# A change to a kernel

A Trainium2 kernel in Tile. Each change is traced through the code before it is run; then its result is given, and at the end why.

## The inputs

From the reference program:

~~~python
D_MODEL = 1024
BATCH = 1
SEQ = 256
DEPTH = 2
CTX_LEN = 256
GRID_W = 64
CONV_DIM = 512
CONV_K = 31
NA_HEADS = 8
HEAD_DIM = 64
NA_DIM = NA_HEADS * HEAD_DIM
NA_KH_MAX = 8
NA_KW = 16
ROPE_THETA = 10000.0
FFN_DIM = 2816
FFN_CONV_K = 3
N_BRANCH = 2
EPS = 1e-6
GLU_END = 2 * CONV_DIM
QKV_END = GLU_END + 3 * NA_DIM
IN_DIM = QKV_END + N_BRANCH * D_MODEL
kernel_name = "hybrid_conformer_natten_dit_trunk"
_drawn_inputs = setup_inputs
def setup_inputs(seed: int = 0) -> dict:
    key = jax.random.key(seed)
    ks = jax.random.split(key, 24)
    n = jax.random.normal
    f32 = jnp.float32
    D = D_MODEL
    return {
        "x": n(ks[0], (BATCH, SEQ, D), f32),
        "c": n(ks[1], (BATCH, D), f32),
        "ctx": n(ks[2], (BATCH, CTX_LEN, D), f32),
        "c_ctx": n(ks[3], (D,), f32),
        "w_ada": n(ks[4], (DEPTH, D, 6 * D), f32) * (0.5 * D ** -0.5),
        "b_ada": n(ks[5], (DEPTH, 6 * D), f32) * 0.02,
        "norm1_g": 1.0 + 0.02 * n(ks[6], (DEPTH, D), f32),
        "w_in": n(ks[7], (DEPTH, D, IN_DIM), f32) * D ** -0.5,
        "conv_dw": n(ks[8], (DEPTH, CONV_K, CONV_DIM), f32) * CONV_K ** -0.5,
        "conv_dw_b": n(ks[9], (DEPTH, CONV_DIM), f32) * 0.02,
        "conv_ln_g": 1.0 + 0.02 * n(ks[10], (DEPTH, CONV_DIM), f32),
        "conv_ln_b": n(ks[11], (DEPTH, CONV_DIM), f32) * 0.02,
        "w_conv_out": n(ks[12], (DEPTH, CONV_DIM, D), f32) * CONV_DIM ** -0.5,
        "na_rpb": n(ks[13], (DEPTH, NA_HEADS, 2 * NA_KH_MAX - 1, 2 * NA_KW - 1), f32) * 0.1,
        "w_na_out": n(ks[14], (DEPTH, NA_DIM, D), f32) * NA_DIM ** -0.5,
        "w_out": n(ks[15], (DEPTH, D, D), f32) * D ** -0.5,
        "norm2_g": 1.0 + 0.02 * n(ks[16], (DEPTH, D), f32),
        "w_up": n(ks[17], (DEPTH, D, 2 * FFN_DIM), f32) * D ** -0.5,
        "ffn_dw": n(ks[18], (DEPTH, FFN_CONV_K, 2 * FFN_DIM), f32) * FFN_CONV_K ** -0.5,
        "ffn_dw_b": n(ks[19], (DEPTH, 2 * FFN_DIM), f32) * 0.02,
        "w_down": n(ks[20], (DEPTH, FFN_DIM, D), f32) * FFN_DIM ** -0.5,
        "final_norm_g": 1.0 + 0.02 * n(ks[21], (D,), f32),
    }
def setup_inputs(seed=0):
    import zlib
    import numpy as np
    out = dict(_drawn_inputs(seed))
    spreads = {}
    factors = {'norm1_g': 8.0,
     'conv_dw_b': 8.0,
     'conv_ln_g': 8.0,
     'conv_ln_b': 8.0,
     'na_rpb': 8.0,
     'norm2_g': 6.84,
     'ffn_dw_b': 7.105,
     'final_norm_g': 2.748}
    for name, (base, spread) in spreads.items():
        noise = np.random.default_rng([zlib.crc32(name.encode()), seed]).standard_normal(out[name].shape)
        drawn = base * np.exp(spread * noise) if base else spread * noise
        out[name] = jnp.asarray(drawn.astype(out[name].dtype))
    for name, factor in factors.items():
        out[name] = (out[name] * factor).astype(out[name].dtype)
    return out
~~~

## The kernel

This version passes the check below. Parts that the changes do not touch are left out, as marked.

~~~python
from contextlib import ExitStack
import concourse.bass as bass
import concourse.tile as tile
from concourse import mybir
from concourse._compat import with_exitstack
from concourse.masks import make_identity
F32 = mybir.dt.float32
F32R = mybir.dt.float32r
BF16 = mybir.dt.bfloat16
AF = mybir.ActivationFunctionType
ALU = mybir.AluOpType
AX = mybir.AxisListType
P = 128
D = 1024
KD = D // P
DEPTH = 2
S = 256
GW = 64
HEADS = 8
HD = 64
CONV = 512
KC = CONV // P
TAPS = 31
PAD = TAPS // 2
FFN = 2816
KF = FFN // P
EPS = 1e-6
MASKED = -1.0e30
UW = 1024
LAT, CTX = slice(0, S), slice(S, 2 * S)
BADA, N1G, DW, DWB, LNG, LNB, N2G, FDW, FDB, NPAR = 0, 48, 56, 180, 184, 188, 192, 200, 332, 376
U_GLU0, U_V, U_IN, U_NA, U_CO, U_WO, U_UP, U_DN = 0, 2, 6, 36, 40, 44, 52, 96
NU = 118
T_GLU, T_Q, T_K, T_GATE = 0, 6, 10, 14
SWAP16 = [(i + 16) % 32 for i in range(32)]
@with_exitstack
def trunk(ctx: ExitStack, tc: tile.TileContext, xt, cvec, crow, wall, wada, params, bias_t, rope_t, out):
    nc = tc.nc
    pe, act, dve, pool, sp = nc.tensor, nc.scalar, nc.vector, nc.gpsimd, nc.sync
    PS = bass.MemoryType.PSUM
    cp = ctx.enter_context(tc.tile_pool(name="const", bufs=1))
    xp = ctx.enter_context(tc.tile_pool(name="x", bufs=1))
    wp = ctx.enter_context(tc.tile_pool(name="w", bufs=1))
    hp = ctx.enter_context(tc.tile_pool(name="h", bufs=1))
    tp = ctx.enter_context(tc.tile_pool(name="tmp", bufs=1))
    psp = ctx.enter_context(tc.tile_pool(name="ps", bufs=1, space=PS))
    uid = [0]
    def nm(s):
        uid[0] += 1
        return f"{s}_{uid[0]}"
    BANKS = {"main": 4, "sc": 2, "pt": 1, "po": 1}
    def psum(tag="main"):
        return psp.tile([P, 512], F32, tag=tag, bufs=BANKS[tag], name=nm(tag))
    def tmp(w=512):
        return tp.tile([P, w], F32, tag="t", bufs=5, name=nm("t"))
    def small(shape, tag, bufs=2):
        return tp.tile(shape, F32, tag=tag, bufs=bufs, name=nm(tag))
    def sl(w, i):
        return w[:, i * P : (i + 1) * P]
    side = []
    def add_side(gen):
        side.append(gen)
    def slot():
        for g in list(side):
            try:
                next(g)
            except StopIteration:
                side.remove(g)
    def whole(g):
        while True:
            try:
                next(g)
            except StopIteration as e:
                return e.value
    def finish(g):
        for _ in g:
            pass
        if g in side:
            side.remove(g)
    start = ExitStack()
    ea0 = start.enter_context(tc.tile_pool(name="ea0", bufs=1))
    cv = cp.tile([P, KD, 2], F32, name="cv")
    act.dma_start(cv, cvec)
    par = cp.tile([P, DEPTH * NPAR + KD], F32, name="par")
    act.dma_start(par[:, :DW], params[:, :DW])
    ident = cp.tile([P, P], F32, name="ident")
    make_identity(nc, ident)
    one = cp.tile([P, 1], F32, name="one")
    dve.memset(one, 1.0)
    act.activation(small([P, 1], "wb", 4), one, AF.Silu)
    mhalf = cp.tile([P, 4], F32, name="mhalf")
    dve.memset(mhalf, -0.5)
    sil = ea0.tile([P, 2 * KD + 32], F32, name="sil")
    dve.memset(sil, 0.0)
    act.activation(sil[:, : 2 * KD], cv.rearrange("p k s -> p (k s)"), AF.Silu)
    warm = psum("sc")
    def busy(n):
        for _ in range(n):
            mm = pe.matmul(sl(warm, 0), ident, ident, start=True, stop=True)
        return mm
    queue = [busy(14)]
    def queued(f, *a):
        with tc.issue_after(queue[-1].ins):
            queue.append(f(*a))
    def pr(l, off, n):
        return par[:, l * NPAR + off : l * NPAR + off + n]
    lastdma = [None]
    def raw_unit(src, r=None):
        r = wp.tile([P, UW], F32, tag="raw", bufs=4, name=nm("raw")) if r is None else r
        lastdma[0] = sp.dma_start(r, src)
        return r
    def wparts(l, u, at=None, cuts=2):
        r = wp.tile([P, UW], F32, tag="raw", bufs=4, name=nm("raw"))
        hi = (at or wp).tile([P, UW], F32R, tag="whi", bufs=4, name=nm("whi"))
        lo = (at or wp).tile([P, UW], F32R, tag="wlo", bufs=4, name=nm("wlo"))
# ... lines 116 to 118 left out
        def split(c):
            act.copy(hi[:, c], r[:, c])
            dve.tensor_tensor(lo[:, c], r[:, c], hi[:, c].bitcast(F32), ALU.subtract)
        def more():
            for c in cs[1:]:
                split(c)
        split(cs[0])
        return (hi, lo), more
    def wunit(l, u, at=None, cuts=1):
        w, more = wparts(l, u, at, cuts)
        more()
        return w
    def cols(w, i):
        return sl(w[0], i), sl(w[1], i)
    def mm3(ps, w, xh, xl, start, stop):
        pe.matmul(ps, w[0], xh, start=start, stop=False)
        pe.matmul(ps, w[0], xl, start=False, stop=False)
        pe.matmul(ps, w[1], xh, start=False, stop=stop)
    def group(ps, ws, xh, xl, c):
        n = len(ws)
        for k in range(n):
            mm3(ps[:, c], ws[k], xh[k][:, c], xl[k][:, c], k == 0, k == n - 1)
            if k == n // 2 - 1 and c.stop - c.start > S:
                slot()
        slot()
        return ps
    def unit8(l, u, at=None):
        w = wunit(l, u, at)
        return [cols(w, i) for i in range(KD)]
    mods = [cp.tile([P, 6 * KD, 2], F32, name=f"mod{l}") for l in range(DEPTH)]
    def ada_half(ps, u, r):
        for g in range(4):
            mm = pe.matmul(
                ps[32 * g : 32 * g + 32, :S], sil[:, 8 * u + 2 * g : 8 * u + 2 * g + 32], r[:, g * S : (g + 1) * S],
                start=u == 0, stop=u == 1,
            )
        return mm
    def ada_products(l, j, bank, place=lambda: None):
        ps = psum(bank)
        for u in range(2):
            ada_half(ps, u, raw_unit(wada[l, 2 * j + u], place()))
        return ps
    lastev = [None]
    def ada_rows(ps):
        ev = tmp()[:, :S]
        lastev[0] = act.copy(ev, ps[:, :S])
        return ev
    def ada_sums(l, j, ev):
        n = slice(j, j + 9, 8) if l == 0 and j < 8 else slice(2 * j, 2 * j + 2)
        pt = psum("pt")
        for i in range(2):
            mm = pe.transpose(sl(pt, i), sl(ev, i), ident)
        m = mods[l][:, n, :]
        dve.tensor_reduce(m, pt[:, :S].rearrange("p (i g s) -> p i s g", i=2, g=4)[:, :, 0:2, :], AX.X, ALU.add)
        b = par[:, l * NPAR + BADA : l * NPAR + BADA + 6 * KD][:, n].unsqueeze(2).to_broadcast([P, 2, 2])
        dve.tensor_tensor(m, m, b, ALU.add)
        return mm
    def ada_all(chunks, rest=0):
        for l, j in chunks:
            ev = ada_rows(ada_products(l, j, "sc"))
            yield
            yield
            ada_sums(l, j, ev)
            for _ in range(rest):
                yield
    def across(pool_, s, **kw):
        t = pool_.tile([P, D], F32, name=nm("sb"), **kw)
        sp.dma_start(t, crow[s].partition_broadcast(P))
        with tc.issue_after(lastev[0].ins):
            act.activation(t, t, AF.Silu)
        return t
    pace = [1.0]
    def ada_dots(l, tiles, sb, place=lambda: None):
        left = 0
        for n in tiles:
            while left < len(sb):
                yield
                left += pace[0]
            left -= len(sb)
            r = raw_unit(wada[l, n], place())
            for s, v in enumerate(sb):
                dve.tensor_tensor_reduce(
                    tmp().bitcast(BF16), r, v, 1.0, pr(l, BADA + n, 1), ALU.mult, ALU.add, mods[l][:, n, s : s + 1]
                )
    def ada_now(j, place):
        ev = ada_rows(ada_products(0, j, "po", place))
        yield
        ada_sums(0, j, ev)
        gain(0, 1, N1G, j)
    def mod2(l, part, k):
        return mods[l][:, part * KD + k, :]
    def mod(l, part, k, s):
        return mod2(l, part, k)[:, s : s + 1]
    gains = {}
    def gain(l, part, off, k, ns=2):
        if (l, part) not in gains:
            gains[l, part] = cp.tile([P, KD, 2], F32, name=f"gain{l}_{part}")
        a = gains[l, part][:, k, :ns]
        g = pr(l, off + k, 1).to_broadcast([P, ns])
        dve.scalar_tensor_tensor(a, mod2(l, part, k)[:, :ns], 1.0, g, ALU.add, ALU.mult)
    x = [xp.tile([P, 2 * S], F32, name=f"x{k}") for k in range(KD)]
    class SumSq:
        def __init__(self, T, at, apart):
            self.T, self.n, self.apart = T, 0, apart
            self.acc = at
            self.parts = [self.acc]
        def add(self, src, last=False):
            T = self.T
            if self.n == 0:
                act.activation(self.acc[:, :T], src, AF.Square)
            elif last and T == S and self.apart:
                q = tmp()[:, :T]
                dve.tensor_tensor(q, src, src, ALU.mult)
                self.parts.append(q)
            else:
                q = tmp()[:, :T]
                act.activation(q, src, AF.Square)
                if last and self.apart:
                    self.parts.append(q)
                else:
                    dve.tensor_tensor(self.acc[:, :T], self.acc[:, :T], q, ALU.add)
            self.n += 1
    def sum_squares(n, T, apart=False):
        at = tp.tile([P, 512], F32, tag="ss", name=nm("ss"))
        return [SumSq(T, at[:, i * T : (i + 1) * T], apart) for i in range(n)]
    def rstd(ss, n, bank):
        nt = ss.T // P
        pt = psum("pt")
        for i, p in enumerate(ss.parts):
            for t in range(nt):
                pe.matmul(
                    pt[:, t : t + 1], sl(p, t), one, start=i == 0 and t == 0, stop=i == len(ss.parts) - 1,
                    skip_group_check=True,
                )
        return (yield from root(pt, nt, n, bank))
    def root(pt, nt, n, bank):
        red = small([P, nt], "red")
        mid = dve.tensor_scalar(red, pt[:, :nt], 1.0 / n, EPS, ALU.mult, ALU.add)
        rs = small([P, nt], "rs")
        pool.tensor_tensor(rs, red, mhalf[:, :nt], ALU.pow)
        yield mid
        yield
        pb = psum(bank)
        for t in range(nt):
            pe.transpose(sl(pb, t), rs[:, t : t + 1].to_broadcast([P, P]), ident)
        return pb
    def h_tiles():
        return [[hp.tile([P, 2 * S + 2], F32R, tag=f"h{i}{k}", name=nm("h")) for k in range(KD)] for i in range(2)]
    def modulated(l, pb, scale, shift, k, h, streams):
        hi, lo = h[0][k], h[1][k]
        y = tmp()
        for s in streams:
            c = slice(s * S, (s + 1) * S)
            o = (s - streams[0]) * S
            a, b = gains[l, scale][:, k, s : s + 1], mod(l, shift, k, s)
            dve.scalar_tensor_tensor(y[:, c], x[k][:, c], a, pb[:, o : o + S], ALU.mult, ALU.mult)
            high = act.activation(hi[:, c], y[:, c], AF.Identity, bias=b)
            low = dve.scalar_tensor_tensor(lo[:, c], y[:, c], b, hi[:, c].bitcast(F32), ALU.add, ALU.subtract)
        return high, low
    def norm(l, acc, scale, shift, goff, h, streams, rest=0):
        for _ in range(rest):
            yield
        pb = yield from rstd(acc, D, "po")
        for k in range(KD):
            if streams[0] == 0:
                gain(l, scale, goff, k, 1 if l == DEPTH - 1 and scale == 4 else 2)
        for k in range(KD):
            modulated(l, pb, scale, shift, k, h, streams)
            if k % 2:
                yield
    HALF = [slice(0, HD), slice(HD, P)]
    class Attention:
        def __init__(self, l, eb, T, V, oh, ol):
            self.l, self.eb, self.T, self.V, self.oh, self.ol = l, eb, T, V, oh, ol
            self.todo, self.soft, self.pv, self.n, self.at = [], [], [], 0, 0
            self.ctx, self.pairs, self.last = [], 0, None
        def pair(self, j, q, k, bt, last):
            self.pairs, self.last = self.pairs + 1, last
            self.todo.append((self.n, LAT, [(j, qt, q, k, bt) for qt in range(2)]))
            if self.T > S:
                self.ctx.append((j, None, q, k, None))
                if len(self.ctx) == 2:
                    self.todo.append((self.n, CTX, self.ctx))
                    self.ctx = []
        def busy(self):
            return self.todo or self.soft or self.pv
        def ahead(self, j):
            while any(it[0] <= j for _, _, its in self.todo for it in its):
                self.step(True)
        def run(self):
            while True:
                self.step()
                yield
        def step(self, now=False):
            self.n += 1
            since = self.n - self.at
            if not now and (since < (4 if self.todo else 3 if self.soft else 2) or not self.todo and self.pairs < 4):
                return
            if self.todo and not now and self.n - self.todo[0][0] < 2:
                return
            self.at = self.n
            pv, self.pv = self.pv, []
            soft, self.soft = self.soft, []
            for what, its, pps in soft:
                with tc.issue_after(self.last.ins), tc.issue_after(self.done.ins):
                    self.turn(what, its, pps)
            for work in pv:
                self.values(*work, "sc" if work[0] == CTX and not (soft or self.todo) else "po")
            if self.todo:
                _, what, its = self.todo.pop(0)
                outs = [self.products(it, [psum(t) for t in tags]) for it, tags in zip(its, (("sc", "sc"), ("pt", "main")))]
                self.soft.append((what, its, [(self.scores if what == LAT else self.ctx_scores)(it, o) for it, o in zip(its, outs)]))
        def product(self, out, q, k, c, d):
            for n, (a, b) in enumerate(((0, 0), (0, 1), (1, 0))):
                for o, r in zip(out, HALF):
                    pe.matmul(o, q[r, a, c], k[r, b, d], start=n == 0, stop=n == 2)
        def products(self, it, out):
            j, qt, q, k, bt = it
            if qt is not None:
                self.product(out, q, k, slice(qt * P, (qt + 1) * P), slice(0, 2 * S))
            else:
                for t in range(2):
                    self.product([ps[:, t * S : (t + 1) * S] for ps in out], q, k, slice(S + t * P, S + (t + 1) * P), CTX)
            return out
        def scores(self, it, out):
            qt, bt = it[1], it[-1]
            pps = []
            for i, ps in enumerate(out):
                mx = small([P, 1], "mx")
                p2, b2 = ps.rearrange("p (a k) -> p a k", a=2), bt[:, 2 * qt + i :: 4 - 2 * qt - i, :]
                dve.tensor_tensor_reduce(p2, p2, b2, -1.0, 3.0e38, ALU.add, ALU.min, mx)
                pp = self.eb.tile([P, 512], F32, tag="pp", bufs=4, name=nm("pp"))
                sm = small([P, 1], "sm")
                self.exp = act.activation(pp, ps, AF.Exp, bias=mx, scale=-1.0, accum_out=sm)
                ri = small([P, 1], "ri")
                dve.reciprocal(ri, sm)
                self.done = act.mul(pp, pp, ri)
                pps.append(pp)
            return pps
        def ctx_scores(self, it, out):
            pps = []
            for ps in out:
                mx = small([P, 2], "mx2")
                dve.tensor_reduce(mx, ps.rearrange("p (q k) -> p q k", q=2), AX.X, ALU.max, negate=True)
                pp = self.eb.tile([P, 512], F32, tag="pp", bufs=4, name=nm("pp"))
                sm = small([P, 2], "sm2")
                for t in range(2):
                    c = slice(t * S, (t + 1) * S)
                    self.exp = act.activation(pp[:, c], ps[:, c], AF.Exp, bias=mx[:, t : t + 1], accum_out=sm[:, t : t + 1])
                ri = small([P, 2], "ri2")
                dve.reciprocal(ri, sm)
                for t in range(2):
                    c = slice(t * S, (t + 1) * S)
                    self.done = act.mul(pp[:, c], pp[:, c], ri[:, t : t + 1])
                pps.append(pp)
            return pps
        def turn(self, what, its, pps):
            pts = [self.eb.tile([P, 4, S], F32, tag="pT", bufs=4, name=nm("pT")) for _ in range(2)]
            for n, tags in enumerate((("sc", "sc"), ("pt", "main"))):
                for i, pp in enumerate(pps[n]):
                    pt = psum(tags[i])
                    if what == LAT:
                        for kt in range(4):
                            pe.transpose(sl(pt, kt), sl(pp, kt), ident)
                        act.copy(pts[i][:, :, n * P : (n + 1) * P], pt.rearrange("p (k q) -> p k q", k=4))
                    else:
                        for t in range(2):
                            for kt in range(2):
                                pe.transpose(pt[:, kt * S + t * P : kt * S + (t + 1) * P], sl(pp, 2 * t + kt), ident)
                        act.copy(pts[i][:, 2 * n : 2 * n + 2, :], pt.rearrange("p (k q) -> p k q", k=2))
            js = [its[0][0]] if what == LAT else [it[0] for it in its]
            self.pv.append((what, js, pts))
        def values(self, what, js, pts, bank):
            po = psum(bank)
            kts = range(4) if what == LAT else range(2, 4)
            for n, j in enumerate(js):
                c = slice(n * S, (n + 1) * S)
                for kt in kts:
                    for i in range(2):
                        h = 2 * j + i
                        pe.matmul(
                            po[i * HD : (i + 1) * HD, c], self.V[kt][:, h * HD : (h + 1) * HD],
                            pts[i][:, 2 * n + kt - kts[0], :], start=kt == kts[0], stop=kt == kts[-1],
                        )
            for n, j in enumerate(js):
                c = slice(n * S, (n + 1) * S)
                act.copy(self.oh[j][:, what], po[:, c])
                dve.tensor_tensor(self.ol[j][:, what], po[:, c], self.oh[j][:, what].bitcast(F32), ALU.subtract)
    sums0 = psum("pt")
    def sum0(q, first, last):
        for t in range(4):
            mm = pe.matmul(sums0[:, t : t + 1], sl(q, t), one, start=first and t == 0, stop=last, skip_group_check=True)
        return mm
    ada0 = psum("po")
    for k in range(KD):
        sp.dma_start(x[k], xt[k])
        q = tmp()
        if k < KD - 1:
            act.activation(q, x[k], AF.Square)
        else:
            act.activation(q[:, LAT], x[k][:, LAT], AF.Square)
            dve.tensor_tensor(q[:, CTX], x[k][:, CTX], x[k][:, CTX], ALU.mult)
        if k >= KD - 2:
            queued(sum0, q, False, k == KD - 1)
        elif k % 2:
            dve.tensor_tensor(q, q, prev, ALU.add)
            queued(sum0, q, k == 1, False)
            queued(busy, 3)
        prev = q
        if k >= KD - 3 and k != KD - 2:
            ra = raw_unit(wada[0, k // (KD - 1)])
            if k < KD - 1:
                queued(ada_half, ada0, 0, ra)
    queued(ada_half, ada0, 1, ra)
    h1 = h_tiles()
    for l in range(DEPTH):
        last = l == DEPTH - 1
        NS = 1 if last else 2
        T = NS * S
        ALL = slice(0, T)
        with ExitStack() if last else start as e1a:
            ea = e1a.enter_context(tc.tile_pool(name=f"ea{l}", bufs=1)) if last else ea0
            cb = [ea.tile([P, NS, S], F32, name=f"cb{l}_{j}") for j in range(KC)]
            oh = [ea.tile([P, T], F32R, name=f"oh{l}_{j}") for j in range(4)]
            ol = [ea.tile([P, T], F32R, name=f"ol{l}_{j}") for j in range(4)]
            rope = ea.tile([P, 2, S], F32, name=f"rope{l}")
            NU_ = KC if last else 2
            us = [ea.tile([P, NS, S + 2 * PAD], F32, name=f"u{l}_{i}") for i in range(NU_)]
# ... lines 447 to 449 left out
            def new_gate(pool_, n):
                g = pool_.tile([P, T], F32, name=f"g{l}_{n}")
                gates.append(g)
                return g
            taps = []
            def conv_tap(j, t):
                w = par[:, l * NPAR + DW + j * TAPS + t : l * NPAR + DW + j * TAPS + t + 1]
                src = us[j % NU_][:, :, t : t + S]
                if t == 0:
                    dve.tensor_scalar(cb[j], src, w, pr(l, DWB + j, 1), ALU.mult, ALU.add)
                else:
                    dve.scalar_tensor_tensor(cb[j], src, w, cb[j], ALU.mult, ALU.add)
            rate = [0]
            def conv_run():
                while True:
                    for _ in range(rate[0]):
                        if taps:
                            conv_tap(*taps.pop(0))
                    yield
            def glu(j, pa, pg):
                while taps and taps[0][0] <= j - NU_:
                    conv_tap(*taps.pop(0))
                sg = tmp()
                act.activation(sg[:, :T], pg[:, :T], AF.Sigmoid)
                dve.tensor_tensor(
                    us[j % NU_][:, :, PAD : PAD + S],
                    pa[:, :T].rearrange("p (s t) -> p s t", s=NS),
                    sg[:, :T].rearrange("p (s t) -> p s t", s=NS), ALU.mult,
                )
                taps.extend((j, t) for t in range(TAPS))
            def in_group(t, c, tag="main"):
                return group(psum(tag), unit8(l, U_IN + t), *h1, c)
            def glu_groups(j):
                pa = in_group(T_GLU + 2 * (j - 1), ALL)
                pg = in_group(T_GLU + 2 * (j - 1) + 1, ALL)
                glu(j, pa, pg)
            raw_gates = []
            def gate(pool_, n, raw=True):
                ps = in_group(T_GATE + n, ALL)
                g = new_gate(pool_, n)
                if raw:
                    act.copy(g, ps[:, :T])
                    raw_gates.append(g)
                else:
                    act.activation(g, ps[:, :T], AF.Sigmoid)
            with ExitStack() as e1b:
                eb = e1b.enter_context(tc.tile_pool(name=f"eb{l}", bufs=1))
                V = [eb.tile([P, CONV], F32, name=f"V{l}_{t}") for t in range(4)]
                att = Attention(l, eb, T, V, oh, ol)
                def v_tile(pv, w, k, toks, parts=range(3)):
                    i = k % 2
                    for t in toks:
                        c = slice(t * P, (t + 1) * P)
                        b = slice(i * 512, (i + 1) * 512)
                        for n in parts:
                            pe.matmul(
                                pv[t], h1[n == 1][k][:, c], w[n == 2][:, b], start=k + n == 0, stop=k == KD - 1 and n == 2
                            )
                if l == 0:
                    pv = [psum() for _ in range(4)]
                    places = [0]
                    def place():
                        places[0] += 1
                        if places[0] % 2:
                            return eb.tile([P, UW], F32, tag="q", bufs=2, name=nm("raw"))
                        return eb.tile([P, UW], F32, tag="k", bufs=2, name=nm("raw"))
                    sums = root(sums0, 4, D, "po")
                    next(sums)
                    ev = ada_rows(ada0)
                    rv = wp.tile([P, UW], F32, tag="raw", bufs=4, name=nm("raw"))
                    wv = [wp.tile([P, UW], F32R, tag=t, bufs=4, name=nm(t)) for t in ("whi", "wlo")]
# ... lines 521 to 524 left out
                    wg = [wp.tile([P, UW], F32R, tag=t, bufs=4, name=nm(t)) for t in ("whi", "wlo")]
                    with tc.issue_after(lastev[0].ins):
                        act.copy(wv[0][:, cuts[0]], rv[:, cuts[0]])
                    def low_part(w, r, c):
                        dve.tensor_tensor(w[1][:, c], r[:, c], w[0][:, c].bitcast(F32), ALU.subtract)
                    def more():
                        act.copy(wg[0][:, cuts[0]], rg[:, cuts[0]])
                        act.copy(pb, ps)
                        act.copy(wv[0][:, cuts[1]], rv[:, cuts[1]])
                        act.copy(wg[0][:, cuts[1]], rg[:, cuts[1]])
                        for w, r, c in ((wv, rv, cuts[0]), (wg, rg, cuts[0]), (wv, rv, cuts[1])):
                            low_part(w, r, c)
# ... lines 537 to 539 left out
                    with tc.issue_after(queue[-1].ins):
                        ps = whole(sums)
                        queue.append(busy(6))
                    pb = tp.tile([P, 512], F32, tag="ss", name="rstd0")
                    pg0 = [psum("sc") for _ in range(2)]
                    wgs = {0: wg}
                    parts0 = [(k, i) for k in range(KD) for i in range(2)]
                    def glu0(n):
                        for _ in range(n):
                            k, i = parts0.pop(0)
                            if k == 4 and i == 0:
                                with tc.issue_after(low[0].ins), tc.issue_after(low[1].ins):
                                    wgs[1] = wunit(l, U_GLU0 + 1)
                            wg = wgs[k // 4]
                            mm3(pg0[i], cols(wg, 4 * i + k % 4), h1[0][k][:, ALL], h1[1][k][:, ALL], k == 0, k == KD - 1)
                    for k in range(KD):
                        if k % 2 == 0 and k:
                            with tc.issue_after(low[0].ins), tc.issue_after(low[1].ins):
                                wv = wunit(l, U_V + k // 2, cuts=2)
                        low = modulated(0, ps if k == 0 else pb, 1, 0, k, h1, (0, 1))
                        if k == 0:
                            with tc.issue_after(low[0].ins), tc.issue_after(low[1].ins):
                                more()
                            with tc.issue_after(queue[-1].ins):
                                v_tile(pv, wv, k, range(4), parts=(0,))
                            v_tile(pv, wv, k, range(4), parts=(1,))
                        elif k == 1:
                            with tc.issue_after(low[1].ins):
# ... lines 568 to 572 left out
                        if k + 1 < KD:
                            nxt = ada_now(k + 1, place)
                            next(nxt)
                        v_tile(pv, wv, k, range(4), parts=range(3) if k else (2,))
                        if k + 1 < KD:
                            finish(nxt)
# ... lines 579 to 581 left out
                else:
                    sp.dma_start(rope, rope_t)
                    pg0 = [psum("sc") for _ in range(2)]
                    for uu in range(2):
                        wg = wunit(l, U_GLU0 + uu)
# ... lines 587 to 596 left out
                def qk(j):
                    att.ahead(j - 2)
                    bt = eb.tile([P, 5, S], F32, tag="bias", bufs=2 if last else 1, name=nm("bias"))
                    both = []
                    for what in range(2):
                        w = T if what == 0 else 2 * S
                        sc = HD ** -0.5 if what == 0 else 1.0
                        ps = in_group((T_Q, T_K)[what] + j, slice(0, w))
                        if what == 0:
                            with tc.issue_after(lastdma[0].ins):
                                sp.dma_start(bt, bias_t[l, j])
                        r1, r2 = tmp(), tmp()
                        dve.tensor_tensor(r1[:, LAT], ps[:, LAT], rope[:, 0, :], ALU.mult)
                        dve.stream_shuffle(r2[:, LAT], ps[:, LAT], SWAP16)
                        dve.tensor_tensor(r2[:, LAT], r2[:, LAT], rope[:, 1, :], ALU.mult)
                        dve.tensor_tensor(r1[:, LAT], r1[:, LAT], r2[:, LAT], ALU.add)
                        f = eb.tile([P, 2, w], F32R, tag="qk"[what], bufs=2, name=nm("qk"))
                        for src, c in ((r1, LAT), (ps, CTX))[: w // S]:
                            act.activation(f[:, 0, c], src[:, c], AF.Identity, scale=sc)
                            end = dve.scalar_tensor_tensor(
                                f[:, 1, c], src[:, c], sc, f[:, 0, c].bitcast(F32), ALU.mult, ALU.subtract
                            )
                        both.append(f)
                    att.pair(j, *both, bt, end)
                if l == 0:
                    for t in range(4):
                        act.copy(V[t], pv[t])
                    qk(0)
                    arun = att.run()
# ... lines 626 to 629 left out
                else:
                    wvs = [wunit(l, U_V + uu) for uu in range(4)]
                    for half in range(2):
                        pv = {t: psum() for t in (2 * half, 2 * half + 1)}
                        for k in range(KD):
                            v_tile(pv, wvs[k // 2], k, pv)
                            if k % 2:
                                slot()
                        for t, p in pv.items():
                            act.copy(V[t], p)
                    glu_groups(2)
                    rate[0] = 3
# ... lines 642 to 645 left out
                if last:
                    add_side(arun)
                    for j in range(1, 4):
                        gate(ea, n)
                        n += 1
                        qk(j)
                while att.busy() and n < (14 if last else 5):
                    gate(ea, n)
                    n += 1
# ... lines 655 to 660 left out
            with ExitStack() as e1c:
                ec = e1c.enter_context(tc.tile_pool(name=f"ec{l}", bufs=1))
                if l == 0:
                    sb0 = [across(ec, s) for s in range(2)]
                    def ada_more():
                        yield from ada_all([(0, 8)])
                        yield from ada_dots(0, range(26, 40), sb0)
# ... lines 668 to 670 left out
                sh_ = [ec.tile([P, T], F32R, name=f"sh{l}_{j}") for j in range(KC)]
                sl_ = [ec.tile([P, T], F32R, name=f"sl{l}_{j}") for j in range(KC)]
                def layer_norm():
# ... lines 674 to 680 left out
                    sm = tp.tile([P, 512], F32, tag="ss", name=nm("ss"))
# ... lines 682 to 684 left out
                    yield
                    pm = psum("po")
                    pe.matmul(pm[:, :T], one.to_broadcast([P, P]), sm[:, :T], start=True, stop=True)
                    (s2,) = sum_squares(1, T)
                    for j in range(KC):
# ... lines 690 to 692 left out
                    yield
                    pb = yield from rstd(s2, CONV, "po")
                    for j in range(KC):
                        sg = tmp()
# ... lines 697 to 699 left out
                        dve.scalar_tensor_tensor(flat[j], flat[j], b, sg[:, :T], ALU.add, ALU.mult)
                        act.copy(sh_[j], flat[j])
                        dve.tensor_tensor(sl_[j], flat[j], sh_[j].bitcast(F32), ALU.subtract)
                        yield
# ... lines 704 to 709 left out
                z = h_tiles()
                if not last:
                    g2 = ada_all([(0, j) for j in range(9, 13)], 4)
                    add_side(g2)
                def branch(base, xh, xl):
                    for n in range(0, KD, 2):
                        w = wunit(l, base + n // 2)
                        for i in range(2):
                            yield n + i, group(psum(), [cols(w, 4 * i + k) for k in range(KC)], xh, xl, ALL)
                for n, pa in branch(U_NA, oh, ol):
                    dve.tensor_tensor(gates[KD + n], pa[:, :T], gates[KD + n], ALU.mult)
                finish(ln)
                pace[0] = 0.0
                for n, pc in branch(U_CO, sh_, sl_):
                    t = tmp()[:, :T]
                    dve.tensor_tensor(t, pc[:, :T], gates[n], ALU.mult)
                    dve.tensor_tensor(t, t, gates[KD + n], ALU.add)
                    act.copy(z[0][n][:, :T], t)
                    dve.tensor_tensor(z[1][n][:, :T], t, z[0][n][:, :T].bitcast(F32), ALU.subtract)
                def residual(ss_, ps, part, n, s, off):
                    c = slice(s * S, (s + 1) * S)
                    dve.scalar_tensor_tensor(x[n][:, c], ps[:, off : off + S], mod(l, part, n, s), x[n][:, c], ALU.mult, ALU.add)
                    ss_.add(x[n][:, c], n == KD - 1)
                h2 = z
                RAW = slice(S, 2 * S + 2)
                def plain(k):
                    hi, lo = z[0][k][:, CTX], z[1][k][:, CTX]
                    g = gains[l, 4][:, k, 0:1]
                    lastev[0] = act.activation(hi, x[k][:, LAT], AF.Identity, scale=g)
                    dve.scalar_tensor_tensor(lo, x[k][:, LAT], g, hi.bitcast(F32), ALU.mult, ALU.subtract)
                def plain_shift(k):
                    hi, lo = (z[i][k][:, 2 * S : 2 * S + 2] for i in range(2))
                    b = mod(l, 3, k, 0).to_broadcast([P, 2])
                    act.copy(hi, b)
                    dve.tensor_tensor(lo, b, hi.bitcast(F32), ALU.subtract)
                if not last:
                    finish(g2)
                sss = sum_squares(NS, S)
# ... lines 748 to 751 left out
                NB = KD if last else KD // 2
                for n in range(NB):
                    ps = group(psum(), unit8(l, U_WO + n), *z, ALL)
                    for s in range(NS):
                        residual(sss[s], ps, 2, n, s, s * S)
# ... lines 757 to 762 left out
                for s in range(NS if held else 0):
                    for n, w in zip(range(NB, KD), held):
                        c = slice(s * S, (s + 1) * S)
                        ps = psum()
                        for k in range(KD):
                            mm3(ps[:, c], w[k], z[0][k][:, c], z[1][k][:, c], k == 0, k == KD - 1)
# ... lines 769 to 775 left out
        with ExitStack() as e2:
            ef = e2.enter_context(tc.tile_pool(name=f"ef{l}", bufs=1))
            if not last:
                finish(nl)
                nl = norm(l, sss[1], 4, 3, N2G, h2, (1,))
                add_side(nl)
            else:
                sums = rstd(sss[0], D, "po")
            def ffn_conv(ps, t):
                c = tmp()[:, :T].rearrange("p (s t) -> p s t", s=NS)
                pv_ = ps[:, :T].rearrange("p (s t) -> p s t", s=NS)
                w = [pr(l, FDW + 3 * t + i, 1) for i in range(3)]
                act.activation(c, pv_, AF.Identity, bias=pr(l, FDB + t, 1), scale=w[1])
                dve.scalar_tensor_tensor(
                    c[:, :, 1:], pv_[:, :, : S - 1], w[0], c[:, :, 1:], ALU.mult, ALU.add
                )
                dve.scalar_tensor_tensor(
                    c[:, :, : S - 1], pv_[:, :, 1:], w[2], c[:, :, : S - 1], ALU.mult, ALU.add
                )
                return c
            fh, fl = {}, {}
            def ffn_out(i, pa, pg):
# ... lines 798 to 801 left out
                dve.tensor_tensor(ca_, ca_, cg_, ALU.mult)
                if not last and i == KF - 1:
                    while not both:
                        next(ad)
                if i < KF - 1 or last:
                    a = ef.tile([P, T], F32R, name=f"fh{l}_{i}")
                    b = ef.tile([P, T], F32R, name=f"fl{l}_{i}")
                else:
                    ab = ef.tile([P, 2 * T], F32R, tag="late", name=f"fhl{l}_{i}")
                    a, b = ab[:, :T], ab[:, T:]
                lastev[0] = act.copy(a, ca_)
                dve.tensor_tensor(b, ca_, a.bitcast(F32), ALU.subtract)
                fh[i], fl[i] = a, b
            ups = [U_UP + t for i in range(KF) for t in (i, KF + i)]
            first = [unit8(l, u, ef if last else None) for u in ups[:4]]
            pss = [psum("sc"), psum("sc"), psum(), psum()]
            if last:
                with tc.issue_after(lastev[0].ins):
                    act.activation(small([P, 1], "mx"), one, AF.Silu)
                for k in range(KD):
                    for w, ps in zip(first, pss):
                        mm3(ps[:, : S + 2], w[k], h2[0][k][:, RAW], h2[1][k][:, RAW], k == 0, k == KD - 1)
                    if k == 2:
# ... lines 825 to 829 left out
                rb = ef.tile([P, 512], F32, name="rstd1")
                act.copy(rb[:, LAT], pb[:, LAT])
                for i, ps in enumerate(pss):
                    b = small([P, 1], "wb", 4)
                    act.copy(b, ps[:, S : S + 1])
                    u = ef.tile([P, S], F32, name=f"u{l}_{i}")
                    dve.tensor_tensor(u, ps[:, LAT], rb[:, LAT], ALU.mult)
                    act.activation(u, u, AF.Identity, bias=b)
                    pss[i] = u
            else:
                for k in range(KD):
                    for w, ps in zip(first, pss):
                        mm3(ps[:, LAT], w[k], h2[0][k][:, LAT], h2[1][k][:, LAT], k == 0, k == KD - 1)
                    slot()
                finish(nl)
            for i in range(2):
                if not last:
                    for k in range(KD):
                        for w, ps in zip(first[2 * i : 2 * i + 2], pss[2 * i : 2 * i + 2]):
                            mm3(ps[:, CTX], w[k], h2[0][k][:, CTX], h2[1][k][:, CTX], k == 0, k == KD - 1)
                if not last:
                    ffn_out(i, pss[2 * i], pss[2 * i + 1])
            if not last:
                sb = [across(ef, 0), across(ef, 1, tag="late")]
                both = []
                def ada_later():
                    yield from ada_dots(0, range(40, 48), sb)
                    yield from ada_dots(1, range(0, 16), sb)
                    both.append(True)
                    yield from ada_dots(1, range(16, 40), sb[:1])
                ad = ada_later()
                add_side(ad)
                pace[0] = 0.7
            for i in range(2, KF):
                w = [unit8(l, ups[2 * i + t]) for t in range(2)]
                pa, pg = (group(psum(), w_, *h2, ALL) for w_ in w)
                ffn_out(i, pa, pg)
                if last and i in (3, 4):
                    ffn_out(i - 3, pss[2 * i - 6], pss[2 * i - 5])
            if not last:
                h1 = h_tiles()
            if last:
# ... lines 872 to 874 left out
            NB = 0 if last else KD - 2
            if not last:
                pace[0] = 0.55
            else:
                pace[0] = 0.3
                row = lambda: ef.tile([P, UW], F32, tag="row", bufs=2, name=nm("row"))
                add_side(ada_dots(1, range(40, 48), [across(ef, 0)], row))
            for streams, ns in [((0, 1), range(NB)), *(((s,), range(NB, KD)) for s in range(NS))]:
                wu = None
                c = slice(streams[0] * S, (streams[-1] + 1) * S)
                for n in ns:
                    ps = psum()
                    for k in range(KF):
                        t = n * KF + k
                        if t % 8 == 0 or not wu:
                            wu = wunit(l, U_DN + t // 8)
                        mm3(ps[:, c], cols(wu, t % 8), fh[k][:, c], fl[k][:, c], k == 0, k == KF - 1)
# ... lines 892 to 895 left out
                    if last:
                        scaled = act.mul(x[n][:, CTX], x[n][:, LAT], par[:, DEPTH * NPAR + n : DEPTH * NPAR + n + 1])
                        if n == KD - 2:
                            with tc.issue_after(scaled.ins):
                                act.activation(small([P, 1], "wb", 4), one, AF.Sqrt)
                if not last and streams == (0,):
                    finish(ad)
                if not last and len(streams) == 1:
                    nl = norm(1, sss[streams[0]], 1, 0, N1G, h1, streams, streams[0])
                    add_side(nl)
            if last:
                std, rs = small([P, 2], "red"), small([P, 2], "rs")
                pt = psum("pt")
                for i, p in enumerate(sss[0].parts):
                    for t in range(2):
                        pe.matmul(
                            pt[:, t : t + 1], sl(p, t), one, start=i == 0 and t == 0, stop=i == len(sss[0].parts) - 1,
                            skip_group_check=True,
                        )
                act.activation(std, pt[:, 0:2], AF.Sqrt, bias=eps, scale=1.0 / D)
                dve.reciprocal(rs, std)
                pb = psum("po")
                for t in range(2):
                    pe.transpose(sl(pb, t), rs[:, t : t + 1].to_broadcast([P, P]), ident)
                for k in range(0, KD, 2):
                    y = tmp()
                    for i in range(2):
                        c = slice(i * S, (i + 1) * S)
                        dve.tensor_tensor(y[:, c], x[k + i][:, CTX], pb[:, LAT], ALU.mult)
                        if k == 0:
                            sp.dma_start(out[0][:, c], y[:, c])
                    if k:
                        sp.dma_start(out[k // 2], y)
def _tiles(w):
    import numpy as np
    k, n = w.shape
    return np.ascontiguousarray(w.reshape(k // P, P, n // P, P).transpose(2, 1, 0, 3)).reshape(n // P, P, k)
def _units(w_in, w_conv_out, w_na_out, w_out, w_up, w_down):
    import numpy as np
    t_in = _tiles(w_in)
    glu0 = [np.concatenate([t_in[0][:, h], t_in[4][:, h]], axis=1) for h in (slice(0, 512), slice(512, 1024))]
    v = w_in[:, 2048:2560].reshape(4, 2, P, 512).transpose(0, 2, 1, 3).reshape(4, P, UW)
    glu = [t_in[i] for j in range(1, 4) for i in (j, 4 + j)]
    branch = [np.concatenate(list(_tiles(w)[i : i + 2]), axis=1) for w in (w_na_out, w_conv_out) for i in range(0, 8, 2)]
    down = _tiles(w_down).reshape(8, P, KF, P).transpose(0, 2, 1, 3).reshape(22, 8, P, P)
    down = down.transpose(0, 2, 1, 3).reshape(22, P, UW)
    return np.stack([*glu0, *v, *glu, *t_in[8:16], *t_in[20:36], *branch, *_tiles(w_out), *_tiles(w_up), *down])
def _ada_units(w):
    import numpy as np
    u = np.ascontiguousarray(w.transpose(0, 2, 1)).reshape(DEPTH, 48, P, UW).copy()
    u[0, :16] = w[0][:, : 2 * D].reshape(2, 4, P, 2, 8, P).transpose(4, 0, 2, 1, 3, 5).reshape(16, P, UW)
    u[0, 16:26] = w[0].reshape(2, 4, P, 24, S).transpose(3, 0, 2, 1, 4)[8:13].reshape(10, P, UW)
    return u
def _rope_tables():
    import numpy as np
    half = HD // 2
    inv = (np.float32(10000.0) ** (-np.arange(0, half, 2, dtype=np.float32) / np.float32(half))).astype(np.float32)
    t = np.arange(S)
    pos = np.stack([(t // GW), (t % GW)]).astype(np.float32)
    d = np.arange(P) % HD
    ang = pos[d // half] * inv[d % 16][:, None]
    cos, sin = np.cos(ang.astype(np.float64)), np.sin(ang.astype(np.float64))
    sin = np.where((d % half < 16)[:, None], -sin, sin)
    return np.stack([cos, sin], axis=1).astype(np.float32)
# ... lines 960 to 965 left out
    at = np.where(inside, kc[None] - c[:, None] + 15, 0)
# ... lines 967 to 972 left out
def kernel(**inputs):
# ... lines 974 to 978 left out
    def chan(v):
        return v.reshape(-1, P).T
# ... lines 981 to 1005 left out
    args = [
        nc.dram_tensor(f"in_{n}", v.shape, mybir.dt.from_np(v.dtype), kind="ExternalInput").ap()
        for n, v in arrays.items()
    ]
    out = nc.dram_tensor("out_0", (KD // 2, P, 2 * S), F32, kind="ExternalOutput").ap()
# ... lines 1011 to 1016 left out
~~~

## The check

Each version is built for the chip and then run in the instruction-level simulator with its race detector on. The run must end, and the outputs must be finite and agree with the reference within bounds. A version can fail by a data race, a semaphore race, a deadlock, NaN or inf, wrong values, a read of memory that it has not written, or a refusal by the build. The simulator fills memory that was never written with NaN and refuses most reads of bytes that still belong to an earlier tile. Tile gives a tile its slot at its first write; tiles of one tag take their slots in the order in which the code first writes them, while other ready work may be reordered; a deadlock over slots is found when the kernel is built.

## Change 1, to the kernel above

~~~diff
--- before.py
+++ after.py
@@ -319,14 +319,14 @@
             self.at = self.n
             pv, self.pv = self.pv, []
             soft, self.soft = self.soft, []
+            for work in pv:
+                self.values(*work, "sc" if work[0] == CTX and not (soft or self.todo) else "po")
             for what, its, pps in soft:
                 with tc.issue_after(self.last.ins), tc.issue_after(self.done.ins):
                     self.turn(what, its, pps)
-            for work in pv:
-                self.values(*work, "sc" if work[0] == CTX and not (soft or self.todo) else "po")
             if self.todo:
                 _, what, its = self.todo.pop(0)
-                outs = [self.products(it, [psum(t) for t in tags]) for it, tags in zip(its, (("sc", "sc"), ("pt", "main")))]
+                outs = [self.products(it, [psum(t) for t in tags]) for it, tags in zip(its, (("main", "main"), ("sc", "sc")))]
                 self.soft.append((what, its, [(self.scores if what == LAT else self.ctx_scores)(it, o) for it, o in zip(its, outs)]))
         def product(self, out, q, k, c, d):
             for n, (a, b) in enumerate(((0, 0), (0, 1), (1, 0))):
@@ -373,22 +373,23 @@
                 pps.append(pp)
             return pps
         def turn(self, what, its, pps):
-            pts = [self.eb.tile([P, 4, S], F32, tag="pT", bufs=4, name=nm("pT")) for _ in range(2)]
+            pT = self.eb.tile([P, 2, 4, S], F32, tag="pT", bufs=2, name=nm("pT"))
             for n, tags in enumerate((("sc", "sc"), ("pt", "main"))):
+                outs = [psum(t).rearrange("p (i s q) -> p i s q", i=2, s=4) for t in tags]
                 for i, pp in enumerate(pps[n]):
-                    pt = psum(tags[i])
+                    for s in range(4):
+                        src = s if what == LAT else s % 2 * 2 + s // 2
+                        for pt, r in zip(outs, HALF):
+                            pe.transpose(pt[:, i, s], sl(pp, src)[r], ident[r, r])
+                for pt, r in zip(outs, HALF):
                     if what == LAT:
-                        for kt in range(4):
-                            pe.transpose(sl(pt, kt), sl(pp, kt), ident)
-                        act.copy(pts[i][:, :, n * P : (n + 1) * P], pt.rearrange("p (k q) -> p k q", k=4))
+                        act.copy(pT[:, :, :, n * P + r.start : n * P + r.stop], pt)
                     else:
-                        for t in range(2):
-                            for kt in range(2):
-                                pe.transpose(pt[:, kt * S + t * P : kt * S + (t + 1) * P], sl(pp, 2 * t + kt), ident)
-                        act.copy(pts[i][:, 2 * n : 2 * n + 2, :], pt.rearrange("p (k q) -> p k q", k=2))
+                        to = pT[:, :, 2 * n : 2 * n + 2].rearrange("p i k (t q) -> p i (k t) q", t=2)
+                        act.copy(to[:, :, :, r], pt)
             js = [its[0][0]] if what == LAT else [it[0] for it in its]
-            self.pv.append((what, js, pts))
-        def values(self, what, js, pts, bank):
+            self.pv.append((what, js, pT))
+        def values(self, what, js, pT, bank):
             po = psum(bank)
             kts = range(4) if what == LAT else range(2, 4)
             for n, j in enumerate(js):
@@ -398,7 +399,7 @@
                         h = 2 * j + i
                         pe.matmul(
                             po[i * HD : (i + 1) * HD, c], self.V[kt][:, h * HD : (h + 1) * HD],
-                            pts[i][:, 2 * n + kt - kts[0], :], start=kt == kts[0], stop=kt == kts[-1],
+                            pT[:, i, 2 * n + kt - kts[0]], start=kt == kts[0], stop=kt == kts[-1],
                         )
             for n, j in enumerate(js):
                 c = slice(n * S, (n + 1) * S)
~~~

### Trace

1. The diff, hunk by hunk.
 - `step`: the loop over `pv` (`values`) moves ahead of the loop over `soft` (`turn`).
 - `step`: the score banks change from ("sc","sc"),("pt","main") to ("main","main"),("sc","sc"). The pool has 4 main, 2 sc, 1 pt and 1 po.
 - `turn`: four-buffer `[P, 4, S]` tiles become `pT` `[P, 2, 4, S]` with two buffers.
 - `turn`: each 128x128 transpose becomes two transposes of 64 rows, one bank per row half, followed by one ACT copy per half.
 - `values`: the moving operand becomes `pT[:, i, 2 * n + kt - kts[0]]`.

2. Order in `step`. Could `values` now read a `pT` before `turn` fills it? `pv, self.pv = self.pv, []` takes the works first, and `turn` appends to the fresh list. Step m writes `pT`, and step m+1 reads it. In step m+1 `values` is written before the new `turn`, so a new `pT` is first written after the reads of the old one appear in the code. At most one older tile is alive beside the new one, so two buffers suffice. The bank choice for `values` reads `soft` and `self.todo`, which no moved line alters before it. This closes.

3. Does `issue_after(self.done.ins)` create a cycle? `done` is the ACT `mul` of the last traced scores, from an earlier step. `turn` traces only PE and ACT work, and its ACT copies already need those `pp` tiles. `values` adds ACT and DVE work ahead of it that needs only the old `pT`, `V` and the bank "po" or "sc". No edge runs back.

4. Space. The old `pT`: 4 buffers of 4*256*4 = 4096 bytes, 16384 in all. The new: 2 buffers of 2*4*256*4 = 8192 bytes, also 16384. SBUF use does not grow. The bank counts stay 8.

5. Main banks. `glu_groups` holds `pa` until `glu`, and `pg` is being accumulated while `slot()` runs inside `group`. Can a step there need more than four?
 - The step's `turn` takes one "main" in its n=1 trip, which ACT copies out at once. `products` then takes two.
 - With `pa` and `pg` held, the turn's tile is third. The first product tile is fourth. The second product tile needs a release, which is the copy of the turn's tile.
 - That copy depends on the transposes and `pp`, all earlier in the code. It does not depend on `pg` finishing.
 - Earlier product tiles are released by `tensor_tensor_reduce` (LAT) or `tensor_reduce` (CTX) and the `Exp`, traced right after the products in the previous step. They need `bt` (LAT only), `mx` or `mx2`, and `pp` slots, and nothing in a later PE group.
 Steps without `now` need at least four counts while `todo` is non-empty. `ahead` runs at the start of `qk`, with no unfinished group of its own. No cycle appears in the printed callers; the calls at lines 626 to 629 and 642 to 645 are left out.

6. The sc banks. The scores of the second item occupy both until their `Exp`. The next step's `turn` takes sc, sc in its n=0 trip; that step's `products` take them again after the two copies. In layer 0 `pg0` also uses sc, and its consumer is in left-out lines before `qk(0)` or near it. The old first-item scores took both sc banks too, so the demand per step is the same two. `pt` loses one user. In the final CTX `values`, "sc" is chosen only with no soft or todo work, after the last `turn`.

7. Transpose shapes. `psum(t).rearrange("p (i s q) -> p i s q", i=2, s=4)` gives q = 512/8 = 64. `pt[:, i, s]` is [128, 64]. `sl(pp, src)[r]` is [64, 128], and `ident[r, r]` is a [64, 64] identity on the same partitions. `in.T @ identity` gives [128, 64], which fits. The start partitions 0 and 64 are legal row tiles; `product` already addresses `q[r, a, c]` there. The operands and the output are all F32, so the transposed dtype is kept.

8. Row tiles in one bank. Do the two halves, which can run at the same time, write one bank? The Trainium skill's PSUM page states that different row tiles may not write one bank at once, and that such writes collide. Here `for pt, r in zip(outs, HALF)` sends rows 0 to 63 only to `outs[0]` and rows 64 to 127 only to `outs[1]`. Each `psum()` tile is a whole 2 KiB bank. Both heads `i` share a bank, but with the same row tile, so TensorE's queue order serves. When a bank is reused with another row tile, the earlier tile's reader stands between: the slot is freed only after its ACT copy or `Exp`, which itself waits for the writes. This closes.

9. Flags inside a bank. Eight transposes land on eight disjoint 64-column pieces. A `first_mm` clears bits and leaves data, as the PSUM page states, and nothing accumulates there. The bank is covered in full: 2*4*64 = 512 columns, so the copy reads no unwritten bytes.

10. LAT indices. First trip n=0, i=0, s=0, r=0:64: `pp` of head 0, key block 0, queries 0 to 63, goes to `pT[:, 0, 0, 0:64]`. Middle, i=1, s=2, r=64:128: `pT[:, 1, 2, 64:128]`. Last, n=1, i=1, s=3, r=64:128: `pT[:, 1, 3, 192:256]`. Source and destination are both [128, 2, 4, 64]. `values` reads `pT[:, i, kt]` of 256 columns, all written by n=0 and n=1.

11. CTX indices. `pp` holds column block 2t+kt. `to` merges (k t), so s = 2k+t, and `src = s % 2 * 2 + s // 2` = 2t+k. For s = 0, 1, 2, 3 the sources are 0, 2, 1, 3, matching the old destination `kt * S + t * P`. The steps k = 256 and t = 128 merge into one step of 128, so `p i (k t) q` is a plain pattern. `to[:, :, :, r]` is [128, 2, 4, 64], matching `pt`. The n-th pair fills k rows 2n and 2n+1; `values` reads 2n + kt - 2 for kt 2 and 3, the same rows. No slice is left unwritten.

12. Engine legality. ACT reads fp32 PSUM and writes fp32 SBUF with three free dims, as its memory rules permit. `pe.matmul` in `values` takes an F32 moving operand of [128, 256] beside F32 `V`. The two score outputs still go to separate banks per row half: main and main, or sc and sc.

13. Weighing. The riskiest new access is the pair of concurrent row-half transposes, closed by `zip(outs, HALF)` over separate banks. The next is pressure on the four main banks, closed by the immediate `act.copy` in `turn` and the scores traced with their products. What remains open is unseen callers and the builder's handling of the combined split-and-merge `rearrange`. No printed line leads to a failure, so the forecast is a pass.

Verdict before the run: it passes the check (chance of passing: 83 in 100).

### Result

The version passed the check. It also gave the right result on a Trainium2 chip.

## Why change 1 passed

A near version failed with a data race:

~~~text
PsumBankConflict: PSUM bank conflict (core 0): PE WRITE(sc_169_1016) and the earlier PE WRITE(sc_169_1016) both use PSUM bank 0, partitions 0-31, and nothing orders them: the earlier instruction is PE instruction #460 and engine PE is only synchronized with PE instructions through #387. PSUM collision: two Tensor Engine matmuls from different row tiles (stationary operands at SBUF partitions 0 and 64, tiling mode 64x128) write the same PSUM bank quadrant (partitions 0-127 and 0-127) without ordering. The PE array runs different row tiles of one tiling mode concurrently; on trn2 this is NRT error 1004 (PSUM_COLLISION) at 4 or more fp32 columns per matmul and silently wrong sums at 1-2 columns [cut]
~~~

From that version to this one (the hunks that bear on the fault; one other is left out):

~~~diff
--- before.py
+++ after.py
@@ -374,20 +374,21 @@
             return pps
         def turn(self, what, its, pps):
-            pts = [self.eb.tile([P, 4, S], F32, tag="pT", bufs=4, name=nm("pT")) for _ in range(2)]
+            pT = self.eb.tile([P, 2, 4, S], F32, tag="pT", bufs=2, name=nm("pT"))
             for n, tags in enumerate((("sc", "sc"), ("pt", "main"))):
-                outs = [psum(t) for t in tags]
-                for src in range(4):
-                    o = src * P if what == LAT else src % 2 * S + src // 2 * P
-                    for halves in (HALF, HALF[::-1]):
-                        for pt, pp, r in zip(outs, pps[n], halves):
-                            pe.transpose(pt[:, o + r.start : o + r.stop], sl(pp, src)[r], ident[r, r])
-                for pt, pT in zip(outs, pts):
+                outs = [psum(t).rearrange("p (i s q) -> p i s q", i=2, s=4) for t in tags]
+                for i, pp in enumerate(pps[n]):
+                    for s in range(4):
+                        src = s if what == LAT else s % 2 * 2 + s // 2
+                        for pt, r in zip(outs, HALF):
+                            pe.transpose(pt[:, i, s], sl(pp, src)[r], ident[r, r])
+                for pt, r in zip(outs, HALF):
                     if what == LAT:
-                        act.copy(pT[:, :, n * P : (n + 1) * P], pt.rearrange("p (k q) -> p k q", k=4))
+                        act.copy(pT[:, :, :, n * P + r.start : n * P + r.stop], pt)
                     else:
-                        act.copy(pT[:, 2 * n : 2 * n + 2, :], pt.rearrange("p (k q) -> p k q", k=2))
+                        to = pT[:, :, 2 * n : 2 * n + 2].rearrange("p i k (t q) -> p i (k t) q", t=2)
+                        act.copy(to[:, :, :, r], pt)
             js = [its[0][0]] if what == LAT else [it[0] for it in its]
-            self.pv.append((what, js, pts))
-        def values(self, what, js, pts, bank):
+            self.pv.append((what, js, pT))
+        def values(self, what, js, pT, bank):
             po = psum(bank)
             kts = range(4) if what == LAT else range(2, 4)
~~~

The place most likely to break is `turn`, where each 128-row transpose becomes two 64-row ones, `sl(pp, src)[r]` with `r` from `HALF`. Their stationary rows start at partitions 0 and 64, so they are different row tiles, which the PE array runs at the same time. The deciding rule is in the Trainium skill's PSUM page and in the message: different row tiles of one tiling mode must not write one PSUM bank quadrant unordered.

`for pt, r in zip(outs, HALF)` keeps it. `outs[0]` receives only rows 0 to 63 and `outs[1]` only rows 64 to 127, for both heads and all four `s`. Each `psum()` tile is a full 2 KiB bank, and a bank's next user waits for the `act.copy` that empties it.

The near version looped `for halves in (HALF, HALF[::-1])` with one bank per head, so each bank took the lower rows from one trip and the upper rows from the other. The message names two PE writes to one `sc` tile in bank 0, stationary partitions 0 and 64, mode 64x128, which fits that swap. Binding the bank to the row half goes with the new layout: `pT` holds both heads, and `act.copy` writes 64-query pieces.

The trace in hindsight. The forecast was right. Step 8 decided it: one bank per row half, with a reader before reuse. Steps 10 and 11 recount correctly: 64-column pieces, sources 0, 2, 1, 3, and rows 2n and 2n+1. Step 5 rested on left-out callers, step 6 partly on the place of the reader of `pg0`; step 13 left the `rearrange` builder behaviour open. The pass settles these for this build: it was accepted, and no deadlock over main or sc banks arose. The chip run also gave the right result.

To carry over. When a TensorE transpose or matmul is split by stationary rows into halves at partitions 0 and 64, check that each PSUM bank quadrant receives only one row half until its contents have been read out or a wait or an explicit drain orders the other half.
